# A change to a kernel

A Trainium2 kernel in Tile. Each change is traced through the code before it is run; then its result is given, and at the end why.

## The inputs

From the reference program:

~~~python
D_MODEL = 2048
BATCH = 1
SEQ = 512
DEPTH = 1
MLA_HEADS = 16
QK_NOPE_DIM = 128
QK_ROPE_DIM = 64
V_HEAD_DIM = 128
Q_LORA_RANK = 768
KV_LORA_RANK = 512
ROPE_THETA = 10000.0
Q_BLOCK = 128
MLA_WIDTH = MLA_HEADS * V_HEAD_DIM
SGU_GROUPS = 16
SGU_CHUNK = 128
SGU_WIDTH = D_MODEL
SGU_GROUP_DIM = SGU_WIDTH // SGU_GROUPS
NORM_EPS = 1e-6
IN_SPLITS = (Q_LORA_RANK, KV_LORA_RANK, QK_ROPE_DIM, MLA_WIDTH,
             SGU_WIDTH, SGU_WIDTH, SGU_WIDTH, D_MODEL, D_MODEL)
IN_WIDTH = sum(IN_SPLITS)
kernel_name = "hybrid_mla_sgu_gated_block"
_drawn_inputs = setup_inputs
def setup_inputs(seed: int = 0) -> dict:
    key = jax.random.key(seed)
    ks = jax.random.split(key, 16)
    L, D = DEPTH, D_MODEL
    f32 = jnp.float32
    def nrm(k, shape, fan_in, mult=1.0):
        return jax.random.normal(k, shape, f32) * (mult * fan_in ** -0.5)
    def gain(k, shape):
        return 1.0 + 0.01 * jax.random.normal(k, shape, f32)
    x = jax.random.normal(ks[0], (BATCH, SEQ, D), f32)
    c = jax.random.normal(ks[1], (BATCH, D), f32)
    positions = jnp.broadcast_to(jnp.arange(SEQ, dtype=jnp.int32)[None], (BATCH, SEQ))
    return {
        "x": x,
        "c": c,
        "positions": positions,
        "attn_norm_g": gain(ks[2], (L, D)),
        "w_ada": nrm(ks[3], (L, D, 3 * D), D, 0.1),
        "b_ada": 0.01 * jax.random.normal(ks[4], (L, 3 * D), f32),
        "w_in": nrm(ks[5], (L, D, IN_WIDTH), D),
        "q_norm_g": gain(ks[6], (L, Q_LORA_RANK)),
        "w_uq": nrm(ks[7], (L, Q_LORA_RANK, MLA_HEADS * (QK_NOPE_DIM + QK_ROPE_DIM)), Q_LORA_RANK),
        "kv_norm_g": gain(ks[8], (L, KV_LORA_RANK)),
        "w_ukv": nrm(ks[9], (L, KV_LORA_RANK, MLA_HEADS * (QK_NOPE_DIM + V_HEAD_DIM)), KV_LORA_RANK),
        "sgu_norm_g": gain(ks[10], (L, SGU_WIDTH)),
        "w_spatial": nrm(ks[11], (L, SGU_GROUPS, SGU_CHUNK, SGU_CHUNK), SGU_CHUNK),
        "b_spatial": 1.0 + 0.02 * jax.random.normal(ks[12], (L, SGU_GROUPS, SGU_CHUNK), f32),
        "w_out": nrm(ks[13], (L, D, D), D),
        "final_norm_g": gain(ks[14], (D,)),
    }
def setup_inputs(seed=0):
    import zlib
    import numpy as np
    out = dict(_drawn_inputs(seed))
    spreads = {}
    factors = {'attn_norm_g': 8.0,
     'b_ada': 8.0,
     'q_norm_g': 8.0,
     'w_uq': 8.0,
     'kv_norm_g': 8.0,
     'w_ukv': 8.0,
     'sgu_norm_g': 8.0,
     'w_spatial': 3.948,
     'b_spatial': 8.0,
     'final_norm_g': 5.574}
    for name, (base, spread) in spreads.items():
        noise = np.random.default_rng([zlib.crc32(name.encode()), seed]).standard_normal(out[name].shape)
        drawn = base * np.exp(spread * noise) if base else spread * noise
        out[name] = __import__('jax').numpy.asarray(drawn.astype(out[name].dtype))
    for name, factor in factors.items():
        out[name] = (out[name] * factor).astype(out[name].dtype)
    return out
~~~

## The kernel

This version passes the check below. Parts that the changes do not touch are left out, as marked.

~~~python
import math
from contextlib import ExitStack
import numpy as np
import concourse.bass as bass
import concourse.tile as tile
from concourse import mybir
from concourse.masks import make_identity
from concourse._compat import with_exitstack
F32 = mybir.dt.float32
F32R = mybir.dt.float32r
BF16 = mybir.dt.bfloat16
I32 = mybir.dt.int32
# ... lines 13 to 16 left out
P = 128
D = 2048
S = 512
KC = D // P
NB = S // P
H = 16
# ... lines 23 to 47 left out
class Stream:
# ... lines 49 to 56 left out
        self.before = {}
        self.held, self.look = 0, len(raws)
    def add(self, ap, n, to=None, off=SAME, fetch=None, after=-1, fine=False):
        self.src.append((ap, n, to, off, fetch, after, fine))
# ... lines 61 to 91 left out
    def tile(self, k, e, which, turn):
        if self.src[k][2] is not None:
            return None
        pool, tag, pad, at = which[turn]
        o = self.src[k][3][e] if at is None else at
        return pool.tile([P, GW + pad], F32R, tag=tag, name=f"{tag}_{k}")[:, o:o + GW]
    def pieces(self, k):
# ... lines 99 to 101 left out
        return [(sl, raw[0][:, sl] if len(raw) == 1 else raw[e]) for e, sl in enumerate(sls)]
    def cast_to(self, i):
        i = min(i, len(self.src) - 1)
        while self.n_cast <= i:
            k = self.n_cast
            self.dma_to(k)
            to = self.src[k][2]
            if to is not None:
                self.hi[k] = to()
# ... lines 111 to 114 left out
            for e, (sl, src) in enumerate(self.pieces(k)):
                hi = self.hi[k][0]
                self.nc.scalar.copy(hi[e] if isinstance(hi, list) else hi[:, sl], src)
    def split_to(self, i):
        i = min(i, len(self.src) - 1)
        while self.n_low <= i:
# ... lines 121 to 126 left out
            for e, (sl, src) in enumerate(self.pieces(k)):
                h, l = (hi[e], lo[e]) if isinstance(hi, list) else (hi[:, sl], lo[:, sl])
# ... lines 129 to 140 left out
def trunk_layer(ctx, tc, xT, xn, c, vecs, pos, wada, w1, w2, wv, wv3, wv4, wh, wh15, wq, wqr, wk, wvv, wo, wsT, bsp, gfin, out,
# ... lines 142 to 144 left out
    LEFT, RIGHT = "left", "right"
# ... lines 146 to 154 left out
    def mm3(ps, ah, al, bh, bl, start, stop):
        PE.matmul(ps, ah, bh, start=start, stop=False)
        PE.matmul(ps, ah, bl, start=False, stop=False)
        PE.matmul(ps, al, bh, start=False, stop=stop)
# ... lines 159 to 170 left out
    def nt(p, shape, dt, tag, **kw):
        uid[0] += 1
        return p.tile(shape, dt, tag=tag, name=f"{tag}_{uid[0]}", **kw)
# ... lines 174 to 180 left out
    latp = Scope("lat", side=RIGHT)
    nt(latp.p, [P, 16], F32, "aside")
# ... lines 183 to 203 left out
    rx = nt(latp.p, [P, S], F32, "rx")
    ssv = nt(cst, [P, NB, 5], F32, "ssv")
    rv = nt(cst, [P, NB], F32, "rv")
    cosT = nt(latp.p, [P, S], F32, "cosT")
    sinT = nt(latp.p, [P, S], F32, "sinT")
# ... lines 209 to 220 left out
    lat = {i: nt(latp.p, [P, S], F32, f"lat{i}") for i in (0, 1, 4, 6, 8, 9, 10, 11)}
    nt(latp.p, [P, 32], F32, "between")
    lat.update({i: nt(latp.p, [P, S], F32, f"lat{i}") for i in (2, 3, 5, 7, 12)})
    nt(latp.p, [P, 16], F32, "behind")
    def row_sum(hi, lo):
        ps = bank()
        PE.matmul(ps, ones, hi, start=True, stop=False)
        PE.matmul(ps, ones, lo, start=False, stop=True)
# ... lines 229 to 239 left out
    def both(t, src):
        w = t[0].shape[-1]
        for e, half in enumerate(t):
# ... lines 243 to 254 left out
    for cc, p, i in steps:
        if cc == "v":
            g = ws.add([(wv4[i], 0, 640), (wh[H - 2, 0, i // 4][:, i % 4 * 256:(i % 4 + 1) * 256], 640, 896)], 896)
# ... lines 258 to 270 left out
        gv.append(g)
# ... lines 272 to 293 left out
    for h in range(1, H):
        gq[h] = ws.add(wq[h], 768)
        if h % 2 == 1 and h + 1 < H:
# ... lines 297 to 305 left out
    def weight_sums():
        rounds = [[] for _ in range(H)]
        for m in range(8):
# ... lines 309 to 312 left out
            for n, dst, src, add in ((0, "6", left_[i], False), (0, "3", right_[i], False),
                                     (1, "6", right_[i], True), (1, "3", right_[4 + i], True), (1, "2", left_[i], False),
                                     (2, "2", d["3"], True), (2, "4", left_[4 + i], False), (3, "4", d["2"], True)):
                rounds[r + n].append((d[dst], src, add))
# ... lines 317 to 320 left out
    for s, (p, cs, i) in enumerate(blocks):
# ... lines 322 to 325 left out
        if s in LAST_AT:
            i = LAST_AT.index(s)
            go["7", "b", i] = ws.add(wo[3, 4 + i], GW, to=lambda i=i: last_tiles(i), fine=True)
# ... lines 329 to 365 left out
    def ada_load(j):
        t = nt(ada.p, [P, D], F32, "wada", bufs=4)
        for sl in (halves if j == KC else (slice(0, D),)):
            DMA.dma_start(t[:, sl], wada[j][:, sl])
        ada_tiles[j] = t
    def ada_dot(j):
        t = ada_tiles.pop(j)
        if j == KC:
            for q, sl in enumerate(quarters):
                stt(t[:, sl], t[:, sl], 1.0, cps[q], ALU.mult, ALU.mult, accum_out=dot0[:, q:q + 1])
# ... lines 376 to 379 left out
    def load_before(granule, f, *a):
        ws.before.setdefault(granule, []).append(lambda: f(*a))
# ... lines 382 to 408 left out
    for q in range(4):
        for r in range(per):
            sl = slice(r * (S // per), (r + 1) * (S // per))
            for e in range(2):
                PE.matmul(cps[q][:, sl], pick[:, q * per + r], csplit[:, e], start=e == 0, stop=e == 1)
    for q, sl in enumerate(quarters):
        ACT.copy(cact[:, sl], cps[q])
# ... lines 416 to 421 left out
    for j in range(KC):
# ... lines 423 to 426 left out
        if j > 1:
            wH, wL = get(g1[j], ahead=0)
# ... lines 429 to 434 left out
        if j < 2:
            wH, wL = get(g1[j], ahead=0)
# ... lines 437 to 440 left out
        if j < 4:
            for e, (a, b) in enumerate(((wH, hh[j]), (wH, hl[j]), (wL, hh[j]))):
                for m in range(8):
                    PE.matmul(ps1[m], a[:, cols[m]], b, start=j == 0 and e == 0, stop=False)
        else:
            for m in range(8):
                mm3(ps1[m], wH[:, cols[m]], wL[:, cols[m]], hh[j], hl[j], False, j == KC - 1)
# ... lines 448 to 455 left out
    def fix_to(n, between=None):
# ... lines 457 to 470 left out
        for j in js:
            t = nt(xq.p, [P, S], F32, "t", bufs=2)
            stt(t, xt[j], gxA[:, j:j + 1], rx, ALU.mult, ALU.mult)
            ts_.append(t)
# ... lines 475 to 479 left out
        for j, t in zip(js, ts_):
            stt(hl[j], t, shift[:, j:j + 1], hh[j].bitcast(F32), ALU.add, ALU.subtract)
            rows_left.append(lambda t=t, j=j: ACT.activation(xt[j], t, AF.Identity, bias=shift[:, j:j + 1]))
# ... lines 483 to 491 left out
    for j in range(KC):
        wH, wL = get(g2[j])
        for m in range(5):
            sl = slice(m * P, (m + 1) * P)
            mm3(ps2[m], wH[:, sl], wL[:, sl], hh[j], hl[j], j == 0, j == KC - 1)
        if j == 0:
            PE.matmul(pr, ones, sqh, start=True, stop=False)
            PE.matmul(pr, ones, sql, start=False, stop=True)
            ACT.activation(rx, pr, AF.Sqrt, bias=eps, scale=1.0 / D)
        elif j <= NB:
            DVE.reciprocal(out=rx[:, (j - 1) * P:j * P], in_=rx[:, (j - 1) * P:j * P])
        dot_to(DOTS[j])
        fix_to(FIXED[j])
    for m in (0, 3, 1, 2, 4):
        pend.append(lambda m=m: ACT.copy(lat[8 + m], ps2[m]))
# ... lines 507 to 527 left out
    def store(dst, src):
        made.append((dst, src))
# ... lines 530 to 533 left out
    def lat_scale(i):
        tt(lat[i], lat[i], rx, ALU.mult)
        store(lat_d[i], lat[i])
    def keep(p, tag, ps, w=S, bufs=1):
# ... lines 538 to 546 left out
    def evac_v(n):
        w, c0 = D - V0["v"], V0["v"]
        pl, tag, bufs = (xq.p, "sq", 2) if n < 2 else (latp.p, ("cosT", "sinT")[n % 2], 1)
# ... lines 550 to 562 left out
    WHERE = {"b1": ("cosT", "sinT"), "a6": ("lat8", "lat3"), "a2": ("lat12", "lat0"), "ay": ("cosT", "sinT"), "b6": ("lat8", "lat9"), "b2": ("lat10", "lat0"),
             "b3": ("lat3", "lat12")}
    def keep_v(c, p, n):
        pl, tag, bufs = (latp.p, WHERE[c + p][n], 1) if c + p in WHERE else (xq.p, "sq", 2)
# ... lines 567 to 596 left out
    def keep_z14():
        z14[0] = keep(latp.p, "lat11", psv["z"][0])
    def block(c, p, i, wH, wL):
# ... lines 600 to 604 left out
        for k in range(2):
            ch = 2 * i + k
            xh, xl = rights[int(p)](ch)
            sl = slice(k * w, (k + 1) * w)
            for n in range(2):
                tk = slice(n * P, (n + 1) * P)
                st = ch == 0 and opens
                for m, (x_, w_) in enumerate(((xh, wH), (xh, wL), (xl, wH))):
                    PE.matmul(psv[key][n], x_[:, tk], w_[:, sl], start=st and m == 0, stop=ch == 7 and m == 2,
                              skip_group_check=True)
    def at_step(t_, f, *a):
        early.setdefault(t_, []).append(lambda: f(*a))
# ... lines 617 to 644 left out
    def run_step(t_, wH, wL):
        c, p, i = steps[t_]
        if c == "v":
# ... lines 648 to 651 left out
            for k in range(2):
                j = 2 * i + k
                sl = slice(k * w, (k + 1) * w)
                for n in range(NB):
                    tk = slice(n * P, (n + 1) * P)
                    mm3(psv[c][n], hh[j][:, tk], hl[j][:, tk], wH[:, sl], wL[:, sl], j == 0, j == KC - 1)
                sl = slice(2 * w + k * P, 2 * w + (k + 1) * P)
                mm3(psv["z"][0], wH[:, sl], wL[:, sl], hh[j], hl[j], j == 0, j == KC - 1)
        else:
            block(c, p, i, wH, wL)
# ... lines 662 to 669 left out
    for t_ in range(n_steps - 4):
        if t_ == 5:
            ws.more_raws([(latp.p, ("lat4", "lat5")), (latp.p, ("lat6", "lat7"))])
# ... lines 673 to 675 left out
        wH, wL = get_step(t_, run=2 if t_ == 0 else 1)
# ... lines 677 to 688 left out
        run_step(t_, wH, wL)
# ... lines 690 to 697 left out
    def slot(name, dt=F32):
        return nt(latp.p, [P, S], dt, name)
# ... lines 700 to 705 left out
    def on(s, phase, f, *a):
        assert s >= done[0], (s, done)
        events.setdefault(s, {}).setdefault(phase, []).append(lambda: f(*a))
# ... lines 709 to 724 left out
    for k in range(n_pairs):
# ... lines 726 to 731 left out
        for p, i in turn_:
            slot_of[i][p] = len(order)
            order.append((p, i))
# ... lines 735 to 742 left out
    def transfer(t, k, q, add):
# ... lines 744 to 747 left out
        if h < H - 1:
# ... lines 749 to 794 left out
    for s in range(n_slots):
        def two_splits(s=s):
            hi, lo, src = split(s, s > 0)
            for sl in (quarters[:2] if s == 0 else (slice(0, GW),)):
                if s == 0:
                    ACT.copy(hi[:, sl], src[:, sl])
                split_low(hi[:, sl], lo[:, sl], src[:, sl])
# ... lines 802 to 804 left out
    for k, pair in enumerate(PAIRS):
# ... lines 806 to 859 left out
        ps = bank_for(p, k)[:, :256]
# ... lines 861 to 898 left out
    def v_load(g):
        sgw["v", g % 2] = v = nt(latp.p, [P, NB, P], F32, "lat10")
# ... lines 901 to 958 left out
    def share(i):
        q, ks, _ = shares[i]
        raw, w = share_raw.pop(i), S // len(ks)
        if len(acc) <= q:
            acc.append(slot(("rx", "sinT")[q % 2]))
        for n, k in enumerate(ks):
# ... lines 965 to 980 left out
    def rope_make(s0):
# ... lines 982 to 998 left out
        def two(f, o, x, *a):
            rope.append((0.2, lambda: f(new(o), t[x], *a)))
        def three(o, x, y, op):
            rope.append((0.25, lambda: tt(new(o), t[x], t[y], op)))
        def times(o, x, k, op2=None, k2=None):
            rope.append((0.2, lambda: ts(new(o), t[x], k, k2, ALU.mult, op2)))
        def plus(o, x, k, y):
            rope.append((0.25, lambda: stt(new(o), t[x], k, t[y], ALU.mult, ALU.add)))
# ... lines 1007 to 1012 left out
        def clip(o):
            rope.append((0.2, lambda: ts(t[o], t[o], lim, -lim, ALU.min, ALU.max)))
# ... lines 1015 to 1020 left out
        rope.append((0.2, lambda: DVE.tensor_copy(new("a"), t["x"].bitcast(I32))))
        rope.append((0.2, lambda: ts(t["a"], t["a"], vec[:, C_INVF:C_INVF + 1], None, ALU.mult)))
# ... lines 1023 to 1039 left out
        rope.append((0.2, lambda: ts(t["s"], t["s"], 0.25, None, ALU.add)))
# ... lines 1041 to 1051 left out
        on(s_ + 2, LOAD, lambda: [DMA.dma_start(rope_d[i], t[k]) for i, k in enumerate("pqr")])
# ... lines 1053 to 1055 left out
    for i, (q, ks, _) in enumerate(shares):
# ... lines 1057 to 1062 left out
        used.append(s_)
# ... lines 1064 to 1071 left out
    def lat_sq(i):
        t = lat_in.pop(i)
        if i in (0, 6):
            ss[0] = slot("rx")
# ... lines 1076 to 1083 left out
    def lat_rstd(n):
        pl = bank()
        for e, t in enumerate(ss.pop("parts")):
# ... lines 1087 to 1096 left out
    def last_gates(i):
# ... lines 1098 to 1103 left out
        if i == 10:
            ss["g"] = slot("rx")
# ... lines 1106 to 1111 left out
    for i in (10, 11, 12):
        on(used[-3], LOAD, lat_load, i, n)
        s_ = place(max(used[-3] + 5, s_ + 1), 0.75, last_gates, i)
        used.append(s_)
# ... lines 1116 to 1120 left out
    for lo_, hi_, dim in ((0, 6, 768), (6, 10, 512)):
        for f, us in ((lat_sq, 0.69), (lat_norm, 0.75)):
            for i in range(lo_, hi_):
# ... lines 1124 to 1127 left out
                used.append(s_ + 2 if f is lat_norm else s_)
# ... lines 1129 to 1136 left out
    def rope_load():
        tables.extend([slot("cosT"), slot("sinT")])
        for n, t in enumerate(tables):
# ... lines 1140 to 1143 left out
    def key_load():
# ... lines 1145 to 1147 left out
        kr.append(krn)
    def key_turn():
# ... lines 1150 to 1152 left out
        kr[0] = slot("rx")
# ... lines 1154 to 1163 left out
    def swapped(m2, src):
        for b in range(4):
            s_, d_ = slice(32 * b, 32 * b + 32), slice(32 * (b ^ 1), 32 * (b ^ 1) + 32)
            ACT.copy(m2[d_], src[s_])
    def rotate(out, src, m1, m2):
        tt(m1, src, tables[0], ALU.mult)
        tt(m2, m2, tables[1], ALU.mult)
        tt(out, m1, m2, ALU.add)
# ... lines 1172 to 1179 left out
    def gate_load(n, p, tile):
        q, j = divmod(n, KC)
        if ("c", q) not in gp:
            gp["c", q] = nt(p, [P, S], F32, "cq") if q < 2 else nt(g2p.p, [P, S], F32, f"g{12 + q}")
            DMA.dma_start(gp["c", q], bass.AP(tensor=c_row.tensor, offset=c_row.offset + q * S, ap=[[0, P], [1, S]]))
        gp[n] = tile()
        DMA.dma_start(gp[n], wada[2 * KC + j][:, q * S:(q + 1) * S])
# ... lines 1187 to 1193 left out
    for n in range(2 * KC):
        free = used[-1] if n == KC else used[-2]
        on(free, LOAD, lambda n=n: gate_load(n, sg[0].p, lambda: slot(f"lat{11 + n % 2}")))
        used.append(place(max(free + 7, used[-1] + 1), 0.8, gate_dot, n))
# ... lines 1198 to 1200 left out
    lh, ll, lv, kept = [None] * 10, [None] * 10, [None] * 10, {}
    lat_n = []
    LATS = (("lat6", "lat7"), ("lat11", "lat12"), ("lat0", "lat2"), ("lat10", "lat5"))
    def lat_fetch():
        for i in range(10):
            t = nt(bp.p, [P, S], F32, f"b{6 + i}")
            DMA.dma_start(t, latn_d[i])
            lat_n.append(t)
    def lat_split(i):
        if i < 6:
            lh[i], ll[i] = parts_tiles(i)
        else:
            if i % 2 == 0:
                kept[i] = parts_tiles(6 + (i - 6) // 2)
            lh[i] = kept[i // 2 * 2][i % 2]
            lv[i], ll[i] = (nt(latp.p, [P, S], F32R, tag) for tag in LATS[i - 6])
        g = vec[:, C_GQ + i:C_GQ + i + 1]
        ACT.activation(lh[i], lat_n[i], AF.Copy, scale=g)
        if i > 5:
            nc.gpsimd.dma_start(lv[i], lh[i])
        stt(ll[i], lat_n[i], g, lh[i].bitcast(F32), ALU.mult, ALU.subtract)
    def to_attention():
        nonlocal bp, tp
# ... lines 1224 to 1226 left out
        bp = Scope("B")
        tp = bp.p
        for name in [f"b{i}" for i in range(6, 14)] + ["sig", "b0", "b1", "b2", "b3", "b4", "b14", "b15", "b5"]:
            nt(bp.p, [P, S], F32, name, bufs=3 if name == "sig" else 1)
        lat_fetch()
    last = slot_of[n_pairs - 1]
    on(max(last[2], last[6]) + 1, LOAD, to_attention)
    for i in range(8):
        on(last[3] + 1 + i // 3, BACK, lat_split, i)
    def first_weights(n):
        ws.limit = gr[0] + n
        ws.dma_to(ws.limit)
    on(last[3] - 1, LOAD, first_weights, 0)
    on(last[3], LOAD, first_weights, 1)
    on(last[4] - 1, LOAD, first_weights, 2)
    on(n_slots - 2, SPLIT, lambda: ws.split_to(gr[0]))
    on(n_slots - 1, MISC, lambda: ws.split_to(gq[0]))
    on(n_slots - 1, LOAD, first_weights, 3)
    bp = tp = None
    for s in range(-4, 0):
        done[0] = s
        wH, wL = get_step(n_steps + s, run=0)
        if s == -1:
            xq.close()
            mis = Scope("more")
            sg[0] = Scope("sgu")
        run(s, FIRST, EVAC, GATE)
        run_step(n_steps + s, wH, wL)
        run(s, SPLIT, BACK, MISC, LOAD)
        stores()
    ws.raws, ws.look = [(wp, f"wraw{i}") for i in range(3)], 3
    ws.next_raw = 2
    ws.his, ws.next_hi, ws.next_lo = [(wp, f"w{i}h", PAD[0], None) for i in range(2)], 1, 1
    on(1, BACK, square_of_v, "b", 0, "22")
    def last_quarter(n):
        t = corner("b", n, "21")
        w, c0 = VW["b"], V0["b"]
        on(n, LOAD, stores)
        on(n + 1, LOAD, lambda: DMA.dma_start(v_d[2 + n][:, c0:c0 + w], t[:, :w]))
        on(n + 2, BACK, lambda: ACT.activation(sig()[:, :w], t[:, :w], AF.Square, accum_out=ssv[:, 2 + n, 3:4]))
    def first_gate():
        s_ = sig()
        ACT.activation(s_, z14[0], AF.Sigmoid)
        def op():
            gs[14] = slot("lat6")
            tt(gs[14], z14[0], s_, ALU.mult)
        on(7, GATE, op)
    done[0] = 0
    on(0, BACK, last_quarter, 0)
    on(6, MISC, first_gate)
    on(1, BACK, last_quarter, 1)
    on(4, BACK, v_norm)
    ring[:], n_bank[0] = [bank_of(6), bank_of(7), bank_of(0)], 0
    for s, (p, k) in enumerate(order):
        done[0] = s
        if s > 0:
            evacuate(*order[s - 1], s)
        run(s, FIRST, EVAC, GATE, SPLIT, BACK)
        begin(p, k)
        ps, rt_, (wH, wL) = bank_for(p, k), rights[p], split_of.pop(s)
        cols = [slice(c * P, (c + 1) * P) for c in range(8)]
        first = p in (1, 5, 6)
        for c in range(8):
            xh, xl = rt_(c)
            PE.matmul(ps[:, :256], wH[:, cols[c]], xh, start=c == 0 and first, stop=False, skip_group_check=True)
            PE.matmul(ps[:, :256], wH[:, cols[c]], xl, start=False, stop=False, skip_group_check=True)
            PE.matmul(ps[:, :256], wL[:, cols[c]], xh, start=False, stop=c == 7, skip_group_check=True)
        run(s, MISC, LOAD)
    done[0] = n_slots
    evacuate(*order[-1], n_slots)
    ws.limit = None
    for s in range(n_slots, max(events) + 1):
        done[0] = s
        run(s, *range(7))
    assert not [1 for e in events.values() if any(e.values())]
    for i in (8, 9):
        lat_split(i)
    place = {}
    kept.clear()
    for i, names in {10: "krh krl", 11: "qsa qsb", 12: "th2 tl2", 13: "kh kl", 14: "th0 tl0", 15: "th1 tl1",
# ... lines 1307 to 1313 stand in the diff
        if isinstance(place[name], str):
            return nt(latp.p, list(shape), dt, place[name])
        i, e = place[name]
        if i not in kept:
            kept[i] = parts_tiles(i)
        t = kept[i][e]
        if len(shape) == 3:
            t = t.rearrange("p (n w) -> p n w", n=shape[1])
        return t if dt is F32R else t.bitcast(F32)
    krh, krl = at("krh", F32R), at("krl", F32R)
    hilo(krh, krl, kr[0])
    ring[:], n_bank[0] = [3, 4, 5, 6, 7, 1, 2], 0
    c1[0].close()
    ga = Scope("G")
    g2p = Scope("G2")
    xw = Scope("extra")
    nt(xw.p, [P, GW], F32R, "w2h")
# ... lines 1331 to 1336 stand in the diff
            vt[h] = nt(bp.p, [P, S], F32, f"b{h}")
            DMA.dma_start(vt[h], out_d["t"][h // 8][h % 8])
        gt[h] = nt((ga if h < 8 else g2p).p, [P, S], F32, f"g{h}")
        DMA.dma_start(gt[h], out_d["g"][h // 8][h % 8])
    for h in range(2, H):
        load_before(gk[h], fetch, h)
    rounds = weight_sums()
    qt, kt, vv, qs = {}, {}, {}, {}
    def qproj(h, meanwhile=None, sooner=None):
        wH, wL = get(gq[h])
        if meanwhile:
            meanwhile()
        ps = bank()
        for k in range(6):
            sl = slice(k * P, (k + 1) * P)
            mm3(ps, wH[:, sl], wL[:, sl], lh[k], ll[k], k == 0, k == 5)
        if sooner is not None:
            ws.split_to(sooner)
        qh, ql = at("qh", F32R), at("ql", F32R)
        q0 = nt(full.p, [P, P], F32, "q0")
        ACT.copy(q0, ps[:, :P])
        hilo(qh[:, P:], ql[:, P:], ps[:, P:])
        qt[h] = (qh, ql, q0)
    def rproj(p):
        wH, wL = get(gr[p])
        ps = bank_at(0)
        for k in range(6):
            sl = slice(k * P, (k + 1) * P)
            mm3(ps, wH[:, sl], wL[:, sl], lh[k], ll[k], k == 0, k == 5)
        return ps
    def rfinish(p, src, m2):
        r = at("r", F32)
        rotate(r, src, at("m1", F32), m2)
        a, b = at("qsa", F32R), at("qsb", F32R)
        lo_, hi_ = slice(0, 64), slice(64, 128)
        ACT.copy(a[lo_], r[lo_])
        ACT.copy(b[hi_], r[hi_])
        tt(a[hi_], r[lo_], a[lo_].bitcast(F32), ALU.subtract)
        tt(b[lo_], r[hi_], b[hi_].bitcast(F32), ALU.subtract)
        qs[2 * p], qs[2 * p + 1] = a, b
    def kproj(h):
        wH, wL = get(gk[h])
# ... lines 1379 to 1385 stand in the diff
        k0 = nt(full.p, [P, P], F32, "k0")
        ACT.copy(k0, ps[:, :P])
        hilo(kh, kl, ps)
        kt[h] = (kh, kl, k0)
    def vproj(p):
        wH, wL = get(gvv[p])
        pss = []
        for t2 in range(2):
            ps = bank().rearrange("p (n w) -> p n w", n=2)
            for n in range(2):
                tk = slice((2 * t2 + n) * P, (2 * t2 + n + 1) * P)
                for k in range(4):
                    sl = slice(k * 256, (k + 1) * 256)
                    mm3(ps[:, n], lv[6 + k][:, tk], ll[6 + k][:, tk], wH[:, sl], wL[:, sl], k == 0, k == 3)
            pss.append(ps)
        def finish():
            vv[p] = []
            v3 = nt(full.p, [P, 256], F32, "v3")
            ACT.copy(v3, pss[1][:, 1])
            for t2, ps in enumerate(pss):
                vh = at(f"vh{t2}", F32R, (P, 2, 256))
                vl = at(f"vl{t2}", F32R, (P, 2, 256))
                n = 2 - t2
                hilo(vh[:, :n], vl[:, :n], ps[:, :n])
                vv[p].append((vh, vl))
            vv[p].append(v3)
        merging.insert(0, finish)
    def scores(h):
        qh, ql, q0 = qt.pop(h)
        kh, kl, k0 = kt.pop(h)
        q2 = qs.pop(h)
        s3, s2, s1 = bank(), bank(), bank()
        dst = {3: s3, 2: s2[:, :384], 1: s1[:, :256], 0: s1[:, 256:384]}
        for i in (3, 2, 1, 0):
            ps = dst[i]
            n = (i + 1) * P
            q = slice(i * P, (i + 1) * P)
            if i > 0:
                mm3(ps, qh[:, q], ql[:, q], kh[:, :n], kl[:, :n], True, False)
            else:
                PE.matmul(ps, q0, k0, start=True, stop=False)
            PE.matmul(ps, q2[:, q], krh[:, :n], start=False, stop=False)
            PE.matmul(ps, q2[:, q], krl[:, :n], start=False, stop=True)
        return dst
    def softmax(dst, between=None, early=None):
        if early is not None:
            ws.cast_to(early)
        mx = nt(cst, [P, 12], F32, "mx", bufs=2)
        p1 = at("pt1", F32)
        pr_ = {3: at("pt3", F32), 2: at("pt2", F32)[:, :384], 1: p1[:, :256], 0: p1[:, 256:384], NB: p1[:, 384:]}
        def normalise(i):
            DVE.reciprocal(out=mx[:, 4 + i:6 + i], in_=mx[:, 8 + i:10 + i])
            for q in (i + 1, i):
                ts(pr_[q], pr_[q], mx[:, 4 + q:5 + q], None, ALU.mult)
        for i in (3, 2, 1, 0):
            tt(dst[i][:, i * P:], dst[i][:, i * P:], mask, ALU.add)
            DVE.tensor_reduce(out=mx[:, i:i + 1], in_=dst[i], axis=AX.X, op=ALU.max)
            if i in (2, 0):
                ts(mx[:, i:i + 2], mx[:, i:i + 2], -SCALE, None, ALU.mult)
        for i in (2, 0):
            for q in (i + 1, i):
                ACT.activation(pr_[q], dst[q], AF.Exp, bias=mx[:, q:q + 1], scale=SCALE, accum_out=mx[:, 8 + q:9 + q])
            if i == 0 or not between:
                continue
            between()
        normalise(2)
        normalise(0)
        return pr_
    def transposes(pr_, js, k=None):
        w = sum((NB - j) * P for j in js)
        ps = (bank() if k is None else bank_at(k))[:, :w]
        o = 0
        for j in js:
            for i in range(j, NB):
                PE.transpose(ps[:, o:o + P], pr_[i][:, j * P:(j + 1) * P], ident)
                o += P
        th = at(f"th{js[0]}", F32R)[:, :w]
        tl = at(f"tl{js[0]}", F32R)[:, :w]
        parts = {}
        o = 0
# ... lines 1466 to 1477 left out
    mh, ml = [None] * H, [None] * H
    def pv(h, parts):
        ps = bank()
        hc = slice((h % 2) * P, (h % 2 + 1) * P)
        for j in range(NB):
            if j < NB - 1:
                vh, vl = vv[h // 2][j // 2]
                mm3(ps[:, j * P:], vh[:, j % 2, hc], vl[:, j % 2, hc], parts[j][0], parts[j][1], j == 0, False)
            else:
                PE.matmul(ps[:, j * P:], vv[h // 2][2][:, hc], parts[j], start=False, stop=True)
        return ps
    late = []
    u_pair = []
    def sums_first(j, v, u):
        tt(u, mh[j].bitcast(F32), ml[j].bitcast(F32), ALU.add)
        tt(v[:, right], u[:, right], v[:, right], ALU.subtract)
        tt(u[:, right], u[:, left], u[:, right], ALU.subtract)
    def sums_second(j, v, u):
        tt(u[:, left], v[:, right], u[:, left], ALU.subtract)
        tt(v[:, left], u[:, left], v[:, left], ALU.add)
    def sums_out(j, v, u):
        DMA.dma_start(token_d["V"][j], v)
        DMA.dma_start(token_d["U"][j], u)
    def u_tile(j):
        if j >= 6:
            return nt(tp, [P, S], F32, "sig", bufs=3)
        if j >= 4:
            return nt(latp.p, [P, S], F32, LATS[j - 4][0])
        if j % 2 == 0:
            u_pair[:] = [nt(xw.p, [P, 2, S], F32, "w2h")]
        return u_pair[0][:, j % 2]
    def merge_a(h, ps):
        m = nt(tp, [P, S], F32, "sig", bufs=3)
        tt(m, ps, gt[h], ALU.mult)
        if h < H - 1:
            onto(m, out_d["t"][h // 8][h % 8])
        else:
            tt(m, m, vt[h], ALU.add)
        for dst, src, add in rounds[h]:
            if add:
                onto(dst, src)
            else:
                DMA.dma_start(dst, src)
        def finish():
            mh[h] = nt(bp.p, [P, S], F32R, f"b{h}")
            ml[h] = nt((ga if h < 8 else g2p).p, [P, S], F32R, f"g{h}")
            hilo(mh[h], ml[h], m)
            if h >= 8:
                j = h - 8
                box = []
                to_sum.append(lambda: (box.append(u_tile(j)), sums_first(j, m, box[0])))
                if j < 6:
                    to_sum.append(lambda: (sums_second(j, m, box[0]), sums_out(j, m, box[0])))
                else:
                    to_sum.append(lambda: (sums_second(j, m, box[0]), sums_high(j, m, box[0])))
                    to_sum.append(lambda: sums_low(j, m, box[0]))
        late.append(finish)
    to_sum = []
    def finish_late():
        for f in late:
            f()
        late.clear()
    def sum_late(n=None):
        n = len(to_sum) if n is None else n
        fs, to_sum[:] = to_sum[:n], to_sum[n:]
        for f in fs:
            f()
    def merge(n=None):
        fs, merging[:] = merging[:n], merging[n:] if n else []
        for f in fs:
            f()
    pieces, n = [], 2 * KC
    for w in (5, 3) * 4:
        pieces.append(range(n, n + w))
        n += w
    assert n == 4 * KC
    gp.clear()
    def gate_dots(h):
        for n in pieces[h] if h < len(pieces) else ():
            gate_dot(n)
# ... lines 1558 to 1564 stand in the diff
        row = nt(g2p.p, [P, S], F32, "g14")[:KC, :P]
        DVE.tensor_copy(row, pg[:KC, :P])
        DMA.dma_start(gate_row, row)
    merging = []
# ... lines 1569 to 1575 stand in the diff
    kfinish(0, ps)
    rfinish(0, rps, m2)
    vproj(0)
    gate_loads(0)
    gate_loads(1)
    pbank = {}
    def out_right(p, c):
        if p in "67":
            pair, tk = (V[c][:, 0], V[c][:, 1]), right if p == "6" else left
        elif p in "23":
            pair, tk = U[c], left if p == "2" else right
        else:
            c += 0 if p == "1" else 8
            pair, tk = (mh[c], ml[c]), right if p == "4" else left
        return [t[:, tk] for t in pair]
    def out_block(p, i, n, w, ps, o=0, m=S, opens="165"):
        for k in range(2):
            c = 2 * i + k
            xh, xl = out_right(p, c)
            wh_, wl_ = (t[k] if isinstance(t, list) else t[:, k * S:(k + 1) * S] for t in w)
            tk = slice(n * P, (n + 1) * P)
            for e, (x_, w_) in enumerate(((xh, wh_), (xh, wl_), (xl, wh_))):
                PE.matmul(ps[:, o:o + m], x_[:, tk], w_[:, o:o + m], start=c == 0 and e == 0 and p in opens, stop=c == 7 and e == 2,
                          skip_group_check=True)
    OPENS = {("1", "a"): (0, 1), ("1", "b"): (2, 3), ("5", "a"): (4, 5), ("5", "b"): (6, 7), ("6", "a"): (4, 5), ("6", "b"): (6, 7)}
    def bank_key(p, c):
        return c + ("z" if p in "67" else "w" if p == "5" else "y")
    def run_granule(s):
        p, c, i = blocks[s]
        g = go[p, c, i]
        w = get(g, cast=min(g + 2, len(ws.src) - 1))
        key = bank_key(p, c)
        if i == 0 and (p, c) in OPENS:
            pbank[key] = [bank_at(k) for k in OPENS[p, c]]
        for n in range(2):
            out_block(p, i, n, w, pbank[key][n])
    for h in range(H):
        if h == H - 1:
            ring[:], n_bank[0] = [4, 5, 6, 7], 0
        dst = scores(h)
        more, odd = h + 1 < H, h % 2 == 1
        pair = h // 2 + 1
        rotary = not odd and 2 * pair < H
        if not more:
            a, b = ws.next_hi, 1 - ws.next_hi
            ws.his, ws.next_hi = [(xw.p, "w2h", 0, 0), ws.his[a], ws.his[b]], 0
            run_granule(0)
            pr_ = softmax(dst, lambda: run_granule(1))
            for n, s in ((0, 2), (1, 3), (2, 4)):
                run_granule(s)
                sum_late((1, 2, 0)[n])
        else:
            pr_ = softmax(dst, *((lambda: ws.split_to(gr[pair]), gr[pair]) if rotary else ()))
            qproj(h + 1, merge)
            if rotary:
                rps = rproj(pair)
                gate_dots(h)
                if h > 8:
                    finish_late()
                    sum_late()
        parts_ = {}
        for js in ((0,), (1,), (2, 3)):
            parts_.update(transposes(pr_, js, 0 if h == H - 2 and js == (1,) else None)())
        if more:
            kps = kproj(h + 1)
            kfinish(h + 1, kps)
        else:
            run_granule(5)
            sum_late(1)
            assert not to_sum
            run_granule(6)
        finish_late()
        ops = pv(h, parts_)
        merge_a(h, ops)
        if not odd and 2 * pair < H:
            m2 = at("m2", F32)
            swapped(m2, rps)
        if more and odd:
            rfinish(pair, rps, m2)
            vproj(pair)
            sum_late(1 if more and h < H - 3 else 0)
# ... lines 1657 to 1662 left out
    latp.close()
    spare.update({0: bp.p, 1: ga.p})
# ... lines 1665 to 1680 left out
    def at_out(s, f, *a):
        todo.setdefault(s, []).append(lambda: f(*a))
    def token_load(t, j):
        if t == "U":
            U[j] = nt(bp.p, [P, S], F32R, f"b{j}"), nt(ga.p, [P, S], F32R, f"g{j}")
# ... lines 1686 to 1694 left out
    def sums_high(j, v, u):
        U[j] = nt(bp.p, [P, S], F32R, f"b{j}"), nt(ga.p, [P, S], F32R, f"g{j}")
# ... lines 1697 to 1736 left out
        q, ps = 2 * "ab".index(c), pbank[c + "y"][n]
# ... lines 1738 to 1790 left out
    for n in range(2):
        for e, c in enumerate("ab"):
# ... lines 1793 to 1812 left out
    for s in range(7, len(blocks)):
        run_granule(s)
        if s in LAST_AT:
            wl.append(get(go["7", "b", len(wl)]))
# ... lines 1817 to 1819 left out
        ps = bank_at(b)
# ... lines 1821 to 1823 left out
    ps = [last_product(*part) for part in lasts]
# ... lines 1825 to 1857 left out
    for e in range(2):
        sl = slice(e * w, (e + 1) * w)
        ACT.activation(y[:, sl], y[:, sl], AF.Copy, scale=rs[1])
        DMA.dma_start(out[1][:, sl], y[:, sl])
# ... lines 1862 to 1868 left out
    g2p.close()
    ga.close()
    bp.close()
# ... lines 1872 to 1883 left out
def layouts(inputs):
# ... lines 1885 to 1894 left out
    put("vecs", np.concatenate([
        A["b_ada"][0].reshape(48, P).T, A["attn_norm_g"][0].reshape(KC, P).T, A["q_norm_g"][0].reshape(6, P).T,
        A["kv_norm_g"][0].reshape(4, P).T, A["sgu_norm_g"][0].reshape(H, P).T,
# ... lines 1898 to 1912 left out
    per = np.stack([w[:, b:b + D].reshape(2, 8, P, H, P) for b in (zm0, gm0, u0, zs0, gs0)])
    put("wh", per[:, :, :, :, :H - 1].transpose(4, 0, 1, 3, 2, 5).reshape(H - 1, 5, 2, P, 1024))
    put("wh15", per[3:, :, :, :, H - 1].reshape(2, 8, 2, P, P).transpose(1, 3, 2, 0, 4).reshape(8, P, 512))
    uq = A["w_uq"][0].reshape(6, P, H, 192)
    put("wq", uq[..., :128].transpose(2, 1, 0, 3).reshape(H, P, 768))
    put("wqr", uq[..., 128:].reshape(6, P, 8, 128).transpose(2, 1, 0, 3).reshape(8, P, 768))
    ukv = A["w_ukv"][0].reshape(4, P, H, 256)
    put("wk", ukv[..., :128].transpose(2, 1, 0, 3).reshape(H, P, 512))
# ... lines 1921 to 1925 left out
~~~

## The check

Each version is built for the chip and then run in the instruction-level simulator with its race detector on. The run must end, and the outputs must be finite and agree with the reference within bounds. A version can fail by a data race, a semaphore race, a deadlock, NaN or inf, wrong values, a read of memory that it has not written, or a refusal by the build. The simulator fills memory that was never written with NaN and refuses most reads of bytes that still belong to an earlier tile. Tile gives a tile its slot at its first write; tiles of one tag take their slots in the order in which the code first writes them, while other ready work may be reordered; a deadlock over slots is found when the kernel is built. The race detector takes semaphore waits and drains, with what follows from them, as order. Queue order serves between TensorE's matmuls and transposes, except in the row-tile case below; on another engine it does not order a compute instruction's write after an earlier compute instruction's read, whatever the distance. It also counts as data races, when nothing orders them, two engines on one PSUM bank and 32-partition quadrant, reads included; two matmuls from different row tiles of one tiling mode into one bank and quadrant; and two Pool instructions in which different Q7 cores both read or both write the same 16 partitions, the cores being counted from each operand's start partition. A wait on an engine's compute instruction covers its earlier compute instructions. Most reads of SBUF or PSUM bytes last written under another tensor's name are refused, padding included.

## Change 1, to the kernel above

~~~diff
--- before.py
+++ after.py
@@ -1307,7 +1307,7 @@
                      8: "vh0 vl0", 9: "qh ql"}.items():
         for e, n in enumerate(names.split()):
             place[n] = i, e
-    for n, tag in {"m2": "rx", "r": "lat4", "pt2": "lat4", "pt1": "lat8", "m1": "lat9", "pt3": "lat9",
+    for n, tag in {"m2": "lat9", "r": "lat4", "pt2": "lat4", "pt1": "lat8", "m1": "rx", "pt3": "rx",
                    "vh1": "lat1", "vl1": "lat3"}.items():
         place[n] = tag
     def at(name, dt, shape=(P, S)):
@@ -1331,6 +1331,10 @@
     ws.more_raws([(xw.p, "wraw3")])
     ws.look = 4
     full = Scope("full")
+    lk = []
+    for k, (p, tag, to) in enumerate(((bp, "b14", H - 1), (bp, "b15", H - 4), (g2p, "g13", H - 6), (g2p, "g12", H - 7))):
+        lk.append((nt(p.p, [P, S], F32R, tag), to))
+        nc.gpsimd.dma_start(lk[k][0], ll[6 + k])
     gt, vt = [None] * H, [None] * H
     def fetch(h):
         if h == H - 1:
@@ -1379,7 +1383,8 @@
         ps = bank()
         for k in range(4):
             sl = slice(k * P, (k + 1) * P)
-            mm3(ps, wH[:, sl], wL[:, sl], lh[6 + k], ll[6 + k], k == 0, k == 3)
+            low = lk[k][0] if 0 < h <= lk[k][1] else ll[6 + k]
+            mm3(ps, wH[:, sl], wL[:, sl], lh[6 + k], low, k == 0, k == 3)
         return ps
     def kfinish(h, ps):
         kh, kl = at("kh", F32R), at("kl", F32R)
@@ -1558,7 +1563,7 @@
         gate_loads(h + 2)
     def gate_loads(h):
         for i, n in enumerate(pieces[h] if h < len(pieces) else ()):
-            gate_load(n, None, lambda: nt(bp.p, [P, S], F32, f"b{11 - h % 2 * 3 + i}"))
+            gate_load(n, None, lambda: nt(bp.p, [P, S], F32, f"b{(11, 12, 13, 6, 7, 8, 9, 10)[h % 2 * 5 + i]}"))
     def gate_to_row():
         pg = bank_at(0)
         PE.transpose(pg[:KC, :P], gate, ident)
@@ -1569,7 +1574,7 @@
     for h in range(2):
         fetch(h)
     rps = rproj(0)
-    m2 = at("m2", F32)
+    m2 = nt(latp.p, [P, S], F32, "lat3")
     swapped(m2, rps)
     qproj(0, sooner=gvv[0])
     ps = kproj(0)
~~~

### Trace

1. The diff, hunk by hunk.
 - Placement table: `m2` moves from `rx` to `lat9`; `m1` and `pt3` move from `lat9` to `rx`.
 - After `full = Scope("full")`: four F32R tiles `lk` on `b14`, `b15`, `g13`, `g12`, filled by `nc.gpsimd.dma_start` from `ll[6..9]`, with head limits 15, 12, 10, 9.
 - `kproj`: the low moving operand becomes `lk[k][0]` when `0 < h <= lk[k][1]`, else `ll[6 + k]`.
 - `gate_loads`: tags come from a table of eight names.
 - The first `m2` is a tile on `lat3`.

2. Placement table. Does `rx` still hold live data when `m1` is first written? Its printed last owner is `kr[0] = slot("rx")`, read by `hilo(krh, krl, kr[0])` before attention starts. `m1` is first written in `rfinish(0, ...)`, later in the code. Then `pt3` of head 0 takes `rx` in `softmax`, after `rotate` has read `m1`. At head 1, `pt3` is read by `transposes`, and `rfinish(1, ...)` asks for `m1` after that; at head 2 `pt3` follows again. The pair alternates without an overlap in code order.

3. `m2` on `lat9`: it is written by `swapped` at the end of even head 0, read in `rfinish` at the end of head 1, and written again at the end of head 2. Neither `m1` nor `pt3` shares that tag now, so `m2` survives `softmax(1)`. Had only one of the names moved, `pt3` of head 1 would have needed the slot before `rfinish` read `m2`; both sides moved, so that cycle does not exist.

4. The first `m2` on `lat3`. Does `vl1`, placed on `lat3`, meet it? `swapped(m2, rps)` writes it and `rfinish(0, rps, m2)` uses it last. `vproj(0)` comes next, and its `finish` only goes into `merging`, run by `qproj(1, merge)`. So `vl1` is first written after the last use of `m2`, and the slot passes on then. Size is 2048 bytes per partition for both. The printed earlier owners of `lat3` are kept SGU `v` products and a latent, whose uses have all been traced by the `assert not [...]`.

5. The new DMAs. Are the sources written? `lat_split` writes `ll[6]`, `ll[7]` in the event phase, and `ll[8]`, `ll[9]` in `for i in (8, 9)`, before `full` is made. Both ends are SBUF, F32R, [128, 512]. The Trainium skill's DMA page says a cast during DMA is SWDGE only and that a float32r destination always casts; the queue is GpSimd, so this is legal. `lv[i]` is already filled from `lh[i]` by that same form, and rounding an already rounded F32R value leaves it alone.

6. Destinations `b14`, `b15`. `lat_fetch` put `lat_n[8]` and `lat_n[9]` there; `lat_split(8)` and `lat_split(9)` read them before `lk` is written. Next owners: `b14` goes to `mh[14]`, written by the `finish` of `merge_a(14)`, run from `late` during head 15. `lk[0]` is last read by `kproj(15)` during head 14. That is earlier.

7. `b15` goes to `vt[15]`, loaded by `fetch(15)` hooked before granule `gk[15]`. `lk[1]` is last read in `kproj(12)`. Could the fetch be traced before that read and close a slot cycle? From the get order after `gk[12]`: `gvv[6]`, `gq[13]`, `gr[7]`, `gk[13]`, `gq[14]`, `gk[14]`, `gvv[7]`, `gq[15]`, `gk[15]`, nine granules on. `ws.look` is 4; the exact cast reach in `get` is left out. Nine exceeds four by a wide margin.

8. `g13` goes to `gt[13]`, fetched before `gk[13]`; last read of `lk[2]` is `kproj(10)`. Between them: `gvv[5]`, `gq[11]`, `gr[6]`, `gk[11]`, `gq[12]`, `gk[12]`, `gvv[6]`, `gq[13]`, `gr[7]`, `gk[13]`, ten granules. `g12`: `lk[3]` last read at head 9, then `gq[10]`, `gk[10]`, `gvv[5]`, `gq[11]`, `gr[6]`, `gk[11]`, `gq[12]`, `gk[12]`, eight granules. This is the tightest of the four; the four-granule look leaves four over for casting ahead. Even if the fetch waits, it waits on a matmul whose weights precede it in the stream.

9. Does anything else use `g12` or `g13` early? `gp["c", q]` for q = 2, 3 takes `g{12 + q}`, so `g14` and `g15`; `gate_to_row` takes `g14`. No collision. All four tags were already in their pools at [P, S], so the space total does not grow.

10. `kproj` reads. For h = 0 the condition fails and `ll` is read. For h = 1 all four `lk` are read, h = 10 uses k = 0, 1, 2, h = 12 uses k = 0, 1, and h = 15 uses only k = 0. The inner `k` is local, so `lk[k]` matches `lh[6 + k]`, and the values equal `ll[6 + k]`. Tile tracks the DMA write against the matmul read. `ll` stays allocated until its last read, whether by `vproj` or by `kproj` itself, so the fallback remains valid.

11. `gate_loads`. Widths are 5 and 3. For even h, i = 0..4 gives 11, 12, 13, 6, 7; for odd h, i = 0..2 gives indices 5, 6, 7, hence 8, 9, 10. The index never exceeds 7. The old even list was `b11` to `b15`, so `b14` and `b15` are freed for `lk`: otherwise a gate tile would have needed `lk`'s slot.

12. New users of `b6`, `b7`. Their earlier owners `lat_n[0]`, `lat_n[1]` were read in `lat_split(0)` and `(1)`. The last even load is `gate_loads(6)`, issued from `gate_dots(4)`, and `gate_dots(6)` reads it in head 6. `mh[6]` is written by a `finish` that `finish_late` runs in head 7, and `mh[7]` in head 8. `gate_loads(8)` finds no pieces. The order on both tags holds; lines that call `gate_dots` for odd heads are left out but those tags are unchanged.

13. Pool queue neighbours: the four copies wait only on earlier work (`lat_split`, closed scopes), and later accumulating DMAs from `onto` follow. No wait points forward.

14. Weighing: no step ends in a failure. The riskiest new access is `gt[12]` taking `g12` after `lk[3]`; `0 < h <= lk[k][1]` with `H - 7` ends its reads eight granules ahead. The remaining doubt is in the unprinted lookahead and hidden users of `rx`, `lat3` and `lat9`. The forecast is a pass.

Verdict before the run: it passes the check (chance of passing: 86 in 100).

### Result

The version passed the check. It also gave the right result on a Trainium2 chip.

## Why change 1 passed

A near version deadlocked:

~~~text
DeadlockException: Deadlock detected!
Tile g15_1574_13500 (needed by I-13501, InstDMACopy from kernel.py::1184) is waiting for a slot of tag 'g15' of pool 'G2' (bufs=1); all of that tag's slots are held by g15_1477_12804.
If the tiles on a line above must be live at the same time, raise bufs= for their tag or give some of them another tag.
  line 1885, in kernel: with tile.TileContext(nc) as tc:
~~~

From that version to this one:

~~~diff
--- before.py
+++ after.py
@@ -1333,5 +1333,5 @@
     full = Scope("full")
     lk = []
-    for k, (p, tag, to) in enumerate(((bp, "b14", H - 1), (bp, "b15", H - 3), (g2p, "g15", H - 3), (g2p, "g13", H - 5))):
+    for k, (p, tag, to) in enumerate(((bp, "b14", H - 1), (bp, "b15", H - 4), (g2p, "g13", H - 6), (g2p, "g12", H - 7))):
         lk.append((nt(p.p, [P, S], F32R, tag), to))
         nc.gpsimd.dma_start(lk[k][0], ll[6 + k])
@@ -1575,5 +1575,5 @@
         fetch(h)
     rps = rproj(0)
-    m2 = at("m2", F32)
+    m2 = nt(latp.p, [P, S], F32, "lat3")
     swapped(m2, rps)
     qproj(0, sooner=gvv[0])
~~~

The copies of `ll` most easily break on slots, since each `lk` tile keeps its tag until its last `kproj` read, under `0 < h <= lk[k][1]`. In pool `G2` the gate loads own two tags: `gate_load` makes `gp["c", q]` on `f"g{12 + q}"`, so q = 2 takes `g14` and q = 3 takes `g15`.

The near version put `lk[2]` on `g15` up to `H - 3`, head 13. `pieces[4]` starts at n = 48, where q becomes 3, and `gate_loads(4)` comes from `gate_dots(2)`. The message's `g15_1574_13500`, needed by I-13501, fits that `DMA.dma_start(gp["c", q], ...)`; the holder `g15_1477_12804` is likely `lk[2]`. The gate row needs the slot long before `kproj(13)` can release it. With `bufs=1` that is a cycle. The rule comes from the message.

This version uses `(g2p, "g13", H - 6), (g2p, "g12", H - 7)`. Their next printed owners are `gt[13]` and `gt[12]`, loaded before `gk[13]` and `gk[12]`, while the last reads are `kproj(10)` and `kproj(9)`.

The smaller limit for `b15` and the move of the first `m2` to `lat3` also differ; no run shows what either alone does.

The trace in hindsight. Step 9 decided it: `g14` and `g15` belong to the gate rows, `g12` and `g13` do not, and the near version's message names exactly `g15`. Steps 7 and 8 recount correctly: nine, ten and eight granules.

Step 3 has one false remark: "Had only one of the names moved, `pt3` of head 1 would have needed the slot". Moving `m1` alone would instead put `m1` and the live `m2` together on `rx` in `rotate`; `m2` alone or `pt3` alone gives the stated clash. The forecast does not rest on it.

Steps 7 and 8 rested on an unprinted reach of `get`, and step 12 on an unseen odd-head `gate_dots` call; the pass settles those and the feared hidden users of `rx`, `lat3` and `lat9`.

To carry over. When a long-lived copy is parked on a reused tag of a one-slot pool, list every printed owner of that tag, computed names such as `f"g{12 + q}"` included, and check that the copy's last read comes before the next owner's first write.
